# RWKV-7 chunk setup: half of the scaled-key products moved to GpSimd, and the value transposition regrouped into full-width transposes with a new eviction

A Trainium2 kernel in raw Bass, reviewed for correctness before it was run.

## The reference

~~~python
import math
import jax
import jax.numpy as jnp
from jax import lax
import numpy as np
D_MODEL = 1024
BATCH = 1
SEQ = 512
DEPTH = 1
CHUNK = 64
Q_BLOCK = 128
ROPE_THETA = 10000.0
NORM_EPS = 1e-6
DA_HEADS = 4
DA_QK_DIM = 64
DA_V_DIM = 2 * DA_QK_DIM
DA_WIDTH = DA_HEADS * DA_V_DIM
HG_HEADS = 4
HG_DIM = 128
HG_WIDTH = HG_HEADS * HG_DIM
RW_HEADS = 8
RW_DIM = 64
RW_WIDTH = RW_HEADS * RW_DIM
RW_DECAY_LORA = 64
RW_A_LORA = 64
RW_V_LORA = 32
RW_GATE_LORA = 128
RW_GN_EPS = 64e-5
RW_COLS = (RW_WIDTH, RW_WIDTH, RW_WIDTH, RW_DECAY_LORA, RW_A_LORA, RW_GATE_LORA)
RW_SHIFT_WIDTH = sum(RW_COLS)
RW_SPLIT_IDX = tuple(np.cumsum(RW_COLS)[:-1].tolist())
N_BRANCHES = 3
FFN_HIDDEN = -(-8 * D_MODEL // (3 * 256)) * 256
ADA_WIDTH = 6 * D_MODEL
COL_SIZES = (
    2 * DA_HEADS * DA_QK_DIM, 2 * DA_HEADS * DA_QK_DIM, DA_WIDTH,
    HG_WIDTH, HG_WIDTH, HG_WIDTH, HG_WIDTH,
    RW_SHIFT_WIDTH,
    N_BRANCHES * D_MODEL,
)
IN_COLS = sum(COL_SIZES)
SPLIT_IDX = tuple(np.cumsum(COL_SIZES)[:-1].tolist())
kernel_name = "chunk_causal_hybrid_diffattn_hgrn2_rwkv7"
def rms_norm(x, w, eps=NORM_EPS):
    xf = x.astype(jnp.float32)
    y = xf * lax.rsqrt(jnp.mean(xf * xf, axis=-1, keepdims=True) + eps)
    return (y * w.astype(jnp.float32)).astype(x.dtype)
def rope_tables(positions):
    inv_freq = ROPE_THETA ** (-jnp.arange(0, DA_QK_DIM, 2, dtype=jnp.float32) / DA_QK_DIM)
    ang = positions.astype(jnp.float32)[..., None] * inv_freq
    return jnp.cos(ang), jnp.sin(ang)
def apply_rope(x, cos, sin):
    cos = cos[:, :, None, None, :]
    sin = sin[:, :, None, None, :]
    x1, x2 = jnp.split(x, 2, axis=-1)
    return jnp.concatenate([x1 * cos - x2 * sin, x2 * cos + x1 * sin], axis=-1)
def diff_attention(q, k, v, cos, sin, lam_vecs, subln_w, layer_idx):
    Bn, Sn = q.shape[0], q.shape[1]
    q = apply_rope(q.reshape(Bn, Sn, DA_HEADS, 2, DA_QK_DIM).astype(jnp.float32), cos, sin) * (DA_QK_DIM ** -0.5)
    k = apply_rope(k.reshape(Bn, Sn, DA_HEADS, 2, DA_QK_DIM).astype(jnp.float32), cos, sin)
    v = v.reshape(Bn, Sn, DA_HEADS, DA_V_DIM).astype(jnp.float32)
    lam_init = 0.8 - 0.6 * math.exp(-0.3 * layer_idx)
    lv = lam_vecs.astype(jnp.float32)
    lam = jnp.exp(jnp.sum(lv[0] * lv[1])) - jnp.exp(jnp.sum(lv[2] * lv[3])) + lam_init
    outs = []
    for blk in range(Sn // Q_BLOCK):
        start = blk * Q_BLOCK
        end = start + Q_BLOCK
        s = jnp.einsum('bqhme,bkhme->bhmqk', q[:, start:end], k[:, :end])
        q_chunk = (start + jnp.arange(Q_BLOCK)) // CHUNK
        k_chunk = jnp.arange(end) // CHUNK
        allowed = k_chunk[None, :] <= q_chunk[:, None]
        p = jax.nn.softmax(jnp.where(allowed, s, -jnp.inf), axis=-1)
        pd = p[:, :, 0] - lam * p[:, :, 1]
        outs.append(jnp.einsum('bhqk,bkhd->bqhd', pd, v[:, :end]))
    o = jnp.concatenate(outs, axis=1)
    o = rms_norm(o, subln_w) * (1.0 - lam_init)
    return o.reshape(Bn, Sn, DA_WIDTH)
def hgrn2(f_pre, i_in, q_in, g_in, lb, norm_w):
    Bn, Sn = f_pre.shape[0], f_pre.shape[1]
    nc = Sn // CHUNK
    z = f_pre.astype(jnp.float32)
    lb = lb.astype(jnp.float32)
    log_f = jnp.logaddexp(jnp.log(lb), jnp.log1p(-lb) + jax.nn.log_sigmoid(z))
    key = (1.0 - lb) * jax.nn.sigmoid(-z)
    def to_chunks(t):
        return t.astype(jnp.float32).reshape(Bn, nc, CHUNK, HG_HEADS, HG_DIM).transpose(1, 0, 3, 2, 4)
    causal = jnp.tril(jnp.ones((CHUNK, CHUNK), dtype=bool))
    def chunk_step(state, inp):
        qc, kc, vc, lfc = inp
        b = jnp.cumsum(lfc, axis=2)
        rel = jnp.where(causal[:, :, None], b[:, :, :, None, :] - b[:, :, None, :, :], -jnp.inf)
        scores = jnp.einsum('bhqd,bhkd,bhqkd->bhqk', qc, kc, jnp.exp(rel))
        o_intra = jnp.einsum('bhqk,bhkv->bhqv', scores, vc)
        o_inter = jnp.einsum('bhqd,bhdv->bhqv', qc * jnp.exp(b), state)
        b_last = b[:, :, -1:, :]
        new_state = jnp.exp(b_last)[:, :, 0, :, None] * state + jnp.einsum(
            'bhkd,bhkv->bhdv', kc * jnp.exp(b_last - b), vc)
        return new_state, o_intra + o_inter
    s0 = jnp.zeros((Bn, HG_HEADS, HG_DIM, HG_DIM), jnp.float32)
    _, o = lax.scan(chunk_step, s0, (to_chunks(q_in), to_chunks(key), to_chunks(i_in), to_chunks(log_f)))
    o = o.transpose(1, 0, 3, 2, 4).reshape(Bn, Sn, HG_HEADS, HG_DIM)
    g = jax.nn.silu(g_in.astype(jnp.float32)).reshape(Bn, Sn, HG_HEADS, HG_DIM)
    return (rms_norm(o, norm_w) * g).reshape(Bn, Sn, HG_WIDTH)
def rwkv7(u, mu, w0, w2, a0, a2, g2, k_k, k_a, r_k, gn_w, gn_b, v_first, v_res):
    Bn, Sn = u.shape[0], u.shape[1]
    u = u.astype(jnp.float32)
    u_prev = jnp.pad(u, ((0, 0), (1, 0), (0, 0)))[:, :-1]
    u = u + (u_prev - u) * mu
    r, k, v, w_lo, a_lo, g_lo = jnp.split(u, RW_SPLIT_IDX, axis=-1)
    w = -jax.nn.softplus(-(w0 + jnp.tanh(w_lo) @ w2)) - 0.5
    decay = jnp.exp(-jnp.exp(w))
    a = jax.nn.sigmoid(a0 + a_lo @ a2)
    g = jax.nn.sigmoid(g_lo) @ g2
    if v_res is None:
        v_first = v
    else:
        v0, v1, v2 = v_res
        v = v + (v_first - v) * jax.nn.sigmoid(v0 + (v @ v1) @ v2)
    def heads(t):
        return t.reshape(Bn, Sn, RW_HEADS, RW_DIM)
    kk = heads(k * k_k)
    kk = kk * lax.rsqrt(jnp.maximum(jnp.sum(kk * kk, axis=-1, keepdims=True), 1e-24))
    k = k * (1.0 + (a - 1.0) * k_a)
    r_h, k_h, v_h, w_h, a_h = heads(r), heads(k), heads(v), heads(decay), heads(a)
    def step(state, inp):
        r_t, w_t, k_t, v_t, kk_t, a_t = inp
        sa = jnp.einsum('bhvk,bhk->bhv', state, -kk_t)
        state = (state * w_t[:, :, None, :] + sa[..., None] * (kk_t * a_t)[:, :, None, :]
                 + v_t[..., None] * k_t[:, :, None, :])
        return state, jnp.einsum('bhvk,bhk->bhv', state, r_t)
    s0 = jnp.zeros((Bn, RW_HEADS, RW_DIM, RW_DIM), jnp.float32)
    xs = tuple(t.transpose(1, 0, 2, 3) for t in (r_h, w_h, k_h, v_h, kk, a_h))
    _, o = lax.scan(step, s0, xs)
    o = o.transpose(1, 0, 2, 3)
    mean = jnp.mean(o, axis=-1, keepdims=True)
    var = jnp.mean(jnp.square(o - mean), axis=-1, keepdims=True)
    o = (o - mean) * lax.rsqrt(var + RW_GN_EPS) * gn_w.reshape(RW_HEADS, RW_DIM) + gn_b.reshape(RW_HEADS, RW_DIM)
    o = o + jnp.sum(r_h * k_h * r_k, axis=-1, keepdims=True) * v_h
    return o.reshape(Bn, Sn, RW_WIDTH) * g, v_first
def setup_inputs(seed: int = 0) -> dict:
    key = jax.random.key(seed)
    keys = jax.random.split(key, 40)
    counter = [0]
    def nk():
        counter[0] += 1
        return keys[counter[0] - 1]
    def normal(shape, scale):
        return jax.random.normal(nk(), shape, jnp.float32) * scale
    L, D = DEPTH, D_MODEL
    x = normal((BATCH, SEQ, D), 1.0)
    c = normal((BATCH, D), 1.0)
    offset = jax.random.randint(nk(), (BATCH, 1), 0, 1024, dtype=jnp.int32)
    positions = offset + jnp.arange(SEQ, dtype=jnp.int32)[None, :]
    return {
        "x": x,
        "c": c,
        "positions": positions,
        "ada_w": normal((L, D, ADA_WIDTH), 0.5 * D ** -0.5),
        "ada_b": normal((L, ADA_WIDTH), 0.01),
        "norm_mix_w": 1.0 + normal((L, D), 0.05),
        "norm_ffn_w": 1.0 + normal((L, D), 0.05),
        "w_in": normal((L, D, IN_COLS), D ** -0.5),
        "da_lambda": normal((L, 4, DA_QK_DIM), 0.1),
        "da_subln_w": 1.0 + normal((L, DA_V_DIM), 0.05),
        "hg_lb": normal((L, HG_WIDTH), 0.5),
        "hg_norm_w": 1.0 + normal((L, HG_DIM), 0.05),
        "rw_mu": jax.random.uniform(nk(), (L, RW_SHIFT_WIDTH), jnp.float32, 0.0, 1.0),
        "rw_w0": jax.random.uniform(nk(), (L, RW_WIDTH), jnp.float32, -6.0, -1.0),
        "rw_w2": normal((L, RW_DECAY_LORA, RW_WIDTH), RW_DECAY_LORA ** -0.5),
        "rw_a0": normal((L, RW_WIDTH), 0.1),
        "rw_a2": normal((L, RW_A_LORA, RW_WIDTH), RW_A_LORA ** -0.5),
        "rw_g2": normal((L, RW_GATE_LORA, RW_WIDTH), RW_GATE_LORA ** -0.5),
        "rw_k_k": 0.85 + normal((L, RW_WIDTH), 0.05),
        "rw_k_a": 1.0 + normal((L, RW_WIDTH), 0.05),
        "rw_r_k": normal((L, RW_HEADS, RW_DIM), 0.1),
        "rw_gn_w": 1.0 + normal((L, RW_WIDTH), 0.05),
        "rw_gn_b": normal((L, RW_WIDTH), 0.01),
        "rw_v0": normal((L - 1, RW_WIDTH), 0.1),
        "rw_v1": normal((L - 1, RW_WIDTH, RW_V_LORA), RW_WIDTH ** -0.5),
        "rw_v2": normal((L - 1, RW_V_LORA, RW_WIDTH), RW_V_LORA ** -0.5),
        "w_branch_a": normal((L, DA_WIDTH, D), DA_WIDTH ** -0.5),
        "w_branch_b": normal((L, HG_WIDTH, D), HG_WIDTH ** -0.5),
        "w_branch_c": normal((L, RW_WIDTH, D), RW_WIDTH ** -0.5),
        "w_out": normal((L, D, D), D ** -0.5),
        "ffn_w_in": normal((L, D, 2 * FFN_HIDDEN), D ** -0.5),
        "ffn_w_out": normal((L, FFN_HIDDEN, D), FFN_HIDDEN ** -0.5),
        "final_norm_w": 1.0 + normal((D,), 0.05),
    }
def reference(x, c, positions, ada_w, ada_b, norm_mix_w, norm_ffn_w, w_in, da_lambda, da_subln_w,
              hg_lb, hg_norm_w, rw_mu, rw_w0, rw_w2, rw_a0, rw_a2, rw_g2, rw_k_k, rw_k_a, rw_r_k,
              rw_gn_w, rw_gn_b, rw_v0, rw_v1, rw_v2, w_branch_a, w_branch_b, w_branch_c, w_out,
              ffn_w_in, ffn_w_out, final_norm_w):
    dt = x.dtype
    cos, sin = rope_tables(positions)
    lb_all = jnp.cumsum(jax.nn.softmax(hg_lb.astype(jnp.float32), axis=0), axis=0)
    lb_all = lb_all - lb_all[0]
    c_act = jax.nn.silu(c.astype(jnp.float32))
    v_first = None
    for l in range(DEPTH):
        ada = c_act @ ada_w[l].astype(jnp.float32) + ada_b[l].astype(jnp.float32)
        shift1, scale1, gate1, shift2, scale2, gate2 = [t[:, None, :] for t in jnp.split(ada, 6, axis=-1)]
        h = rms_norm(x, norm_mix_w[l]).astype(jnp.float32) * (1.0 + scale1) + shift1
        u = h.astype(dt) @ w_in[l]
        da_q, da_k, da_v, hg_f, hg_i, hg_q, hg_g, rw_u, gates = jnp.split(u, SPLIT_IDX, axis=-1)
        o_a = diff_attention(da_q, da_k, da_v, cos, sin, da_lambda[l], da_subln_w[l], l)
        o_b = hgrn2(hg_f, hg_i, hg_q, hg_g, lb_all[l], hg_norm_w[l])
        v_res = None if l == 0 else (rw_v0[l - 1], rw_v1[l - 1], rw_v2[l - 1])
        o_c, v_first = rwkv7(rw_u, rw_mu[l], rw_w0[l], rw_w2[l], rw_a0[l], rw_a2[l], rw_g2[l],
                             rw_k_k[l], rw_k_a[l], rw_r_k[l], rw_gn_w[l], rw_gn_b[l], v_first, v_res)
        g_a, g_b, g_c = jnp.split(jax.nn.sigmoid(gates.astype(jnp.float32)), N_BRANCHES, axis=-1)
        merged = g_a * (o_a @ w_branch_a[l]) + g_b * (o_b @ w_branch_b[l]) + g_c * (o_c @ w_branch_c[l])
        mix = merged.astype(dt) @ w_out[l]
        x = x + (gate1 * mix).astype(dt)
        h = rms_norm(x, norm_ffn_w[l]).astype(jnp.float32) * (1.0 + scale2) + shift2
        gate_h, up_h = jnp.split(h.astype(dt) @ ffn_w_in[l], 2, axis=-1)
        ffn = (jax.nn.silu(gate_h) * up_h) @ ffn_w_out[l]
        x = x + (gate2 * ffn).astype(dt)
    return rms_norm(x, final_norm_w)
_drawn_inputs = setup_inputs
def setup_inputs(seed=0):
    import zlib
    import numpy as np
    out = dict(_drawn_inputs(seed))
    spreads = {}
    factors = {'ada_b': 4.685,
     'norm_mix_w': 3.206,
     'norm_ffn_w': 11.448,
     'da_lambda': 5.679,
     'da_subln_w': 49.309,
     'hg_norm_w': 29.911,
     'rw_w2': 7.924,
     'rw_a0': 8.0,
     'rw_k_k': 200.0,
     'rw_k_a': 7.813,
     'rw_gn_w': 64.0,
     'rw_gn_b': 200.0}
    for name, (base, spread) in spreads.items():
        noise = np.random.default_rng([zlib.crc32(name.encode()), seed]).standard_normal(out[name].shape)
        drawn = base * np.exp(spread * noise) if base else spread * noise
        out[name] = jnp.asarray(drawn.astype(out[name].dtype))
    for name, factor in factors.items():
        out[name] = (out[name] * factor).astype(out[name].dtype)
    return out
~~~

## The kernel before

This version passed the check below.

Parts that the change does not touch are left out, as marked.

~~~python
from contextlib import ExitStack
import concourse.bass as bass
from concourse import mybir
F32 = mybir.dt.float32
F32R = mybir.dt.float32r
U8 = mybir.dt.uint8
BF16 = mybir.dt.bfloat16
I32 = mybir.dt.int32
ALU = mybir.AluOpType
ACT = mybir.ActivationFunctionType
AX_X = mybir.AxisListType.X
P = 128
D = 1024
T = 512
KC = D // P
TB = T // P
FFN = 2816
EPS = 1e-6
GN_EPS = 64e-5
DECAY = 0.6065306597126334
LAM_INIT = 0.2
TWO_PI = 6.283185307179586
TURN = (6.28125, 0.0019350051879882812, 3.0198680e-07)
ROUND = 12582912.0
LEVELS = 7
RW_LEVELS = 6
BLOCK_MASKS = 5
PAIRS = T // P
DA_Q, DA_K, DA_V, HG_F, HG_I, HG_Q, HG_G, RW_U, GATES = 0, 512, 1024, 1536, 2048, 2560, 3072, 3584, 5376
V_MU, V_W0, V_A0, V_KK, V_KA, V_RK, V_GNW, V_GNB, V_HGN, V_SUB, V_NM, V_NF, V_C, V_ADAB = (
    0, 14, 18, 22, 26, 30, 34, 38, 42, 43, 44, 52, 60, 68)
NVEC = 116
C_ID, C_ONES, C_FREQ, C_EPS, C_GEPS, C_HPI, N_FIRST = 0, 128, 256, 257, 258, 259, 260
C_BLK, C_MASK, C_MA, C_MB, C_ID32, C_PAR, C_SEL, C_SELT = 260, 388, 648, 712, 776, 808, 810, 842
NCONST = C_SELT + 512
LOOP_PLACES = 8
EARLY = [
# ... lines 38 to 48 left out
E_Z, E_HQ, E_HG, E_QK, E_RW, N_EARLY = 0, 4, 8, 12, 32, 52
def e_gates(j):
    return 20 + 6 * j + (8 if j >= 2 else 0)
def early_parts():
# ... lines 53 to 58 left out
    return parts
def stretch(place):
    total = 0
    for number, places in enumerate(EARLY):
# ... lines 63 to 71 left out
ADA = (0, 4, 1, 5, 2, 6, 3, 7) + tuple(range(12, 20)) + tuple(range(8, 12)) + tuple(range(20, 24))
FFN_LATE = 3
COND = 6
LATE_WITH = (0, 0, 2, 2, 2, 2, 2)
RAW = 3
RING = 2
LOG_AND_EXP = 6
DOWN = 6
BANKS = 8
# ... lines 81 to 314 left out
def build(nc, x, ada_w, w_in, wba, wbb, wbc, w_out, f_in, f_out, w2, a2, g2,
# ... lines 316 to 318 left out
    with ExitStack() as ctx:
        def sb(name, shape, dt=F32):
            return ctx.enter_context(nc.sbuf_tensor(name, shape, dt))
# ... lines 322 to 344 left out
        early_out = nc.dram_tensor("early_out", (N_EARLY, P, T), F32, kind="Internal").ap()
# ... lines 346 to 365 left out
        R = at("R", 16, [P, 4, T])
        K = at("K", 24, [P, 4, T])
        V = at("V", 32, [P, 4, T])
        A = at("A", 40, [P, 4, T])
        B = at("B", 48, [P, 4, T])
# ... lines 371 to 386 left out
        AR = at("AR", 0, [P, 4, 8, 2, 64])
        BK = at("BK", 72, [P, 4, 8, 2, 64])
        X = at("X", 16, [P, 8, 32])
        XB = at("XB", 17, [P, 8, 32])
        LX = at("LX", 18, [P, 8, 32])
        XT = [at("XT0", 20, [P, 8, 64]), at("XT1", 22, [P, 8, 64])]
        UV = [at(f"UV{p}", 24 + 4 * p, [P, 2, 4, 2, 64]) for p in range(2)]
        SC = [at(f"SC{p}", 40 + 8 * p, [P, 2, 8, P]) for p in range(2)]
        KBtok = [at(f"KBtok{ab}", 88.25 + 2 * ab, [P, T]) for ab in range(2)]
        rhs_u = at("rhs_u", 92.25, [P, 256])
        M = at("M", 94.25, [P, 4, 64])
# ... lines 398 to 401 left out
        Z = at("Z", 40, [P, 4, T])
# ... lines 403 to 409 left out
        ST = at("ST", 80, [P, TB, 4, P])
        U = at("U", 80, [P, 4, T])
# ... lines 412 to 429 left out
        sg = [at("sg0", 0, [P, 3, 2, T])[:, :, :, :], at("sg1", 48, [P, 3, 2, T])[:, :, :, :]]
        sg += [nc.alloc_sbuf_tensor_at(f"sg{2 + n}", [P, 3, 2, T], F32, offset=place)[:, :, :, :] for n, place in enumerate(h_place)]
        br = [at("br0", 12, [P, 2, T])[:, :, :], at("br1", 72, [P, 2, T])[:, :, :]]
        br += [nc.alloc_sbuf_tensor_at(f"br{2 + n}", [P, 2, T], F32, offset=place + 12 * 1024)[:, :, :]
               for n, place in enumerate(h_place)]
        mg_hi = at("mg_hi", 60, [P, KC, T], F32R)
        mg_lo = at("mg_lo", 76, [P, KC, T], F32R)
# ... lines 437 to 449 left out
        psum = [ctx.enter_context(nc.psum_tensor(f"bank{b}", [P, T], F32)) for b in range(BANKS)]
        bank_full = [ctx.enter_context(nc.semaphore(f"bank{b}_full")) for b in range(BANKS)]
        bank_free = [ctx.enter_context(nc.semaphore(f"bank{b}_free")) for b in range(BANKS)]
        raw_loaded = [ctx.enter_context(nc.semaphore(f"raw{s}_loaded")) for s in range(RAW)]
        def sem(name):
            return ctx.enter_context(nc.semaphore(name))
# ... lines 456 to 500 left out
        s_hg_rstd = sem("hg_rstd")
        s_hg_split = sem("hg_split")
        s_hg_sq = sem("hg_sq")
        s_lam_dot = sem("lam_dot")
        s_lam_exp = sem("lam_exp")
        s_lambda_in = sem("lambda_in")
        s_lora_in = sem("lora_in")
        s_masks = sem("masks")
        s_masks_in = sem("masks_in")
        s_max = sem("max")
        s_merged = sem("merged")
        s_mg_hi = sem("mg_hi")
        s_mg_sum = sem("mg_sum")
        s_normed = sem("normed")
        s_x_normed = sem("x_normed")
        s_panel_hi = sem("panel_hi")
        s_panel_taken = sem("panel_taken")
        s_panel_used = sem("panel_used")
        s_positions_in = sem("positions_in")
        s_roped = sem("roped")
        s_rw_e_bk = sem("rw_e_bk")
        s_rw_e_r = sem("rw_e_r")
        s_rw_factor = sem("rw_factor")
        s_rw_recip = sem("rw_recip")
        s_rw_hi = sem("rw_hi")
        s_rw_k_k = sem("rw_k_k")
        s_rw_kk2 = sem("rw_kk2")
        s_rw_lora = sem("rw_lora")
        s_rw_norm = sem("rw_norm")
        s_rw_norm_hi = sem("rw_norm_hi")
        s_rw_norm_lo = sem("rw_norm_lo")
        s_rw_bonus_hi = sem("rw_bonus_hi")
        s_rw_select = sem("rw_select")
        s_rw_prev = sem("rw_prev")
        s_rw_rkk = sem("rw_rkk")
        s_rw_rstd = sem("rw_rstd")
        s_rw_split = sem("rw_split")
        s_rw_sq = sem("rw_sq")
        s_rw_state = sem("rw_state")
        s_rw_sums = sem("rw_sums")
        s_rw_values = sem("rw_values")
        s_rw_zero = sem("rw_zero")
        s_rw_x = sem("rw_x")
# ... lines 544 to 572 left out
        def freed(*use):
            bank, k = plan.of[use]
            return bank_free[bank], k + 1
        weights = [n for n, (kind, _) in enumerate(panels) if kind == "w"]
        ends = panel_ends()
        assert len(ends) == len(weights)
        first_at = [i for i, (kind, _) in enumerate(panels) if kind == "first"]
        streamed = [i for i, (kind, _) in enumerate(panels) if kind != "first"]
        def taken_by(i):
            return streamed.index(i) + 1
# ... lines 583 to 599 left out
        def loaded(eng, n):
            if n in first_at:
                f = first_at.index(n)
                eng.wait_ge(s_cond_in[f], 16)
                return cond[f % COND][:, :, :].rearrange("p k n -> p (k n)")
            place, uses = raw_place(n)
            eng.wait_ge(raw_loaded[place], 16 * uses)
            a, cols = panels[n][1].shape[1:]
            return raw[:, place, 0:a * cols]
        def spilled(u):
            return s_spilled[u % 2], 16 * (u // 2 + 1)
        def split_by(place):
            number, part, end_ = stretch(place)
            return 8 + 2 * number + min(panels_before(part) + 1, panels_before(end_))
        def bcast(ap, *shape):
# ... lines 615 to 621 left out
        def blocks(tile):
            return tile[:, :, :].rearrange("p a (b t) -> p (a b) t", t=P)
        ident = cst[:, C_ID:C_ID + P]
        causal = cst[:, C_MA:C_MA + P].bitcast(BF16)
        ones = cst[:, C_ONES:C_ONES + P]
        pair_ones = cst[:, C_BLK:C_BLK + P]
        SS_HALF = 92
        SS, RSTD, OM_MU, OM_KA, BLAST, HLAST, MX, RS, LR, NLAM, SUBW, NB, SUM, FAC = (
# ... lines 630 to 634 left out
        HALF = (slice(0, 64), slice(64, 128))
        QUARTER = tuple(slice(32 * q, 32 * q + 32) for q in range(4))
        def chunks(tile):
            return tile[:, :, :].rearrange("p a (c t) -> p (a c) t", t=64)
        O = AR[:, :, :, :, :].rearrange("p a c w t -> p (a c) w t")[:, :, 0, :]
# ... lines 640 to 649 left out
        def _(sp):
            sp.dma_start(vrow[:, :], vecs).then_inc(s_vectors_in, 16)
            sp.dma_start(cst[:, 0:N_FIRST], consts[:, 0:N_FIRST]).then_inc(s_constants_in, 16)
            for tb in range(TB):
                sp.dma_start(x_in[:, tb, :], x[tb * P:tb * P + P, :]).then_inc(s_x_in[tb], 16)
            for n, (kind, src) in enumerate(panels):
                if kind == "first":
                    f = first_at.index(n)
                    if f >= COND:
                        cond_released(sp, f - COND)
                    sp.dma_start(cond[f % COND][:, :, :], src).then_inc(s_cond_in[f], 16)
                    continue
                place = raw_place(n)[0]
                if taken_by(n) > RAW:
                    sp.wait_ge(s_panel_taken, taken_by(n) - RAW)
                if taken_by(n) - RAW == taken_by(weights[in_place]):
                    slot_released(sp, in_place)
                a, cols = src.shape[1:]
                dst = raw[:, place, 0:a * cols].rearrange("p (a n) -> p a n", a=a)
                sp.dma_start(dst, src).then_inc(raw_loaded[place], 16)
            for tb in range(TB):
                for n in range(2):
                    cols_ = slice(n * T, n * T + T)
                    sp.wait_ge(s_y_ready, 2 * tb + n + 1)
                    sp.dma_start(out[tb * P:tb * P + P, cols_], y[:, tb, cols_]).then_inc(s_stored, 16)
            sp.wait_ge(s_stored, 16 * 2 * TB)
        @block.gpsimd
        def _(pool):
            pool.wait_ge(*full("row", 7))
            pool.dma_start(cst[:, N_FIRST:NCONST], consts[:, N_FIRST:NCONST]).then_inc(s_constants_late, 16)
            pool.dma_start(lev_f32[:, :], levels).then_inc(s_masks_in, 16)
            def gate_bias(g):
                pool.dma_start(gate_row[:, g, :], gate_b[3 * D * g + 2 * D:3 * D * g + 3 * D].rearrange(
                    "(a n) -> a n", a=1).to_broadcast([P, D])).then_inc(s_gate_bias_in, 16)
            gate_bias(0)
            pool.dma_start(lora_w[0:64, 0, :], w2).then_inc(s_lora_in, 16)
            pool.dma_start(lora_w[64:128, 0, :], a2).then_inc(s_lora_in, 16)
            pool.dma_start(lora_w[:, 1, :], g2).then_inc(s_lora_in, 16)
            pool.wait_ge(s_masks_in, 16)
            nc.gpsimd.tensor_copy(masks[:, :], lev_f32[:, :]).then_inc(s_masks, 1)
            pool.wait_ge(s_masks, up(s_masks))
            pool.wait_ge(s_constants_late, 16)
            nc.gpsimd.tensor_copy(select[:, :], cst[0:8, C_SELT:C_SELT + T]).then_inc(s_rw_select, 1)
            pool.wait_ge(s_rw_select, up(s_rw_select))
            pool.wait_ge(s_rw_state, 1)
            pool.dma_start(pos_i[:, :], positions.rearrange("(a n) -> a n", a=1).to_broadcast([P, T])
                           ).then_inc(s_positions_in, 16)
            pool.dma_start(lam_in[:, :], lam.rearrange("(a n) -> a n", a=1).to_broadcast([P, 256])
                           ).then_inc(s_lambda_in, 16)
            def reload(dst, u, n, arrived):
                pool.wait_ge(*spilled(u + n - 2))
                pool.wait_ge(*spilled(u + n - 1))
                pool.dma_start(dst, early_out[u:u + n].rearrange("u p t -> p u t")).then_inc(arrived, 16)
            def whole_inverse(n):
                if n >= 2:
                    pool.wait_ge(*full("rw u", n - 2, 1))
                pool.wait_ge(s_rw_xt, (RW_LEVELS - 2) * (n + 1))
                blocks_ = bcast(XB[:, :, :].unsqueeze(2), P, 8, 2, 32)
                own = bcast(cst[:, C_PAR:C_PAR + 2].unsqueeze(1).unsqueeze(3), P, 8, 2, 32)
                nc.gpsimd.tensor_tensor(XT[n % 2][:, :, :].rearrange("p h (b t) -> p h b t", b=2), blocks_, own, ALU.mult)\
                    .then_inc(s_rw_blocks, 1)
                pool.wait_ge(s_rw_blocks, up(s_rw_blocks))
            for c in range(PAIRS):
                if c >= 2:
                    pool.wait_ge(*full("rw o", c - 2))
                for g in range(2):
                    nc.gpsimd.memset(UV[c % 2][HALF[1 - g], :, :, g, :], 0.0).then_inc(s_rw_zero, 1)
                    pool.wait_ge(s_rw_zero, up(s_rw_zero))
                if c:
# ... lines 719 to 738 left out
            reload(qk[:, 1, :, :], E_QK + 4, 4, s_k_in)
            for j, ready in enumerate((("early", E_RW + 7), ("da pt", 4 * TB - 1), ("early", N_EARLY - 1), None)):
                if ready:
                    pool.wait_ge(*full(*ready))
# ... lines 743 to 751 left out
        def _(act):
# ... lines 753 to 757 left out
            def split_hi():
                m = split_next[0]
                split_next[0] += 1
                if m >= len(weights):
                    return
                src = loaded(act, weights[m])
                if freed_by[m] is not None:
                    slot_released(act, freed_by[m])
                elif m == len(weights) - 1:
                    act.wait_ge(*full("ffn", FFN // 256 - 1, 1, 1))
                do(hi_slots[slots[m]][:, 0:src.shape[1]], src, ACT.Copy).then_inc(s_panel_hi, 1)
                act.wait_ge(s_panel_hi, up(s_panel_hi))
            evicted = [0]
            def evict(place):
                for part in early_parts()[:stretch(place)[1]]:
                    u = evicted[0]
                    if part[1] != u or not part[5]:
                        continue
                    evicted[0] += 1
# ... lines 777 to 781 left out
                    act.dma_start(early_out[u], stage[:, u % 2, :]).then_inc(s_spilled[u % 2], 16)
            def early(place):
                evict(place)
                while split_next[0] < split_by(place):
                    split_hi()
            def norm_root(k, tb, src, dst):
                if k:
                    act.wait_ge(s_x1_ready, TB + tb + 1)
                else:
                    act.wait_ge(s_x_in[tb], 16)
                do(dst[:, tb, :], src[:, tb, :], ACT.Square, accum_out=col(SS + tb)).then_inc(s_act_step, 1)
                act.wait_ge(s_act_step, up(s_act_step))
                do(col(RSTD + tb), col(SS + tb), ACT.Sqrt, scale=1.0 / D, bias=cst[:, C_EPS:C_EPS + 1])\
                    .then_inc(s_rms, 1)
                act.wait_ge(s_rms, up(s_rms))
            def norm_scaled(k, tb, src, dst):
                act.wait_ge(s_rstd, TB * k + tb + 1)
                do(dst[:, tb, :], src[:, tb, :], ACT.Copy, scale=col(RSTD + tb)).then_inc(s_normed, 1)
                act.wait_ge(s_normed, up(s_normed))
            def norm(k, tb, src, dst):
                norm_root(k, tb, src, dst)
                norm_scaled(k, tb, src, dst)
# ... lines 804 to 904 left out
            act.wait_ge(s_rw_recip, 1)
            do(norm_hi[:, :], norms[:, :], ACT.Copy).then_inc(s_rw_norm_hi, 1)
            act.wait_ge(s_rw_norm_hi, up(s_rw_norm_hi))
            early(("rw kn", 1))
            act.wait_ge(s_rw_sums, 4)
            do(shifted[:, :, 1:65], chunks(cum), ACT.Exp, scale=-DECAY).then_inc(s_rw_e_r, 1)
            act.wait_ge(s_rw_e_r, up(s_rw_e_r))
            do(col(FAC, 32), chunks(cum)[:, :, 63], ACT.Exp, scale=-DECAY).then_inc(s_rw_factor, 1)
            act.wait_ge(s_rw_factor, up(s_rw_factor))
            do(cum[:, :, :], cum[:, :, :], ACT.Exp, scale=DECAY).then_inc(s_rw_e_bk, 1)
            act.wait_ge(s_rw_e_bk, up(s_rw_e_bk))
            for x_ in range(2):
                early(("rw sums", 0, x_))
            act.wait_ge(*full("rw bonus"))
            do(bonus_hi[:, :], bank_of("rw bonus")[0:8, :], ACT.Copy).then_inc(s_rw_bonus_hi, 1)
            act.wait_ge(s_rw_bonus_hi, up(s_rw_bonus_hi))
            for n, x_ in ((1, 0), (1, 1), (2, 0)):
                early(("rw sums", n, x_))
            def take_values(n):
                act.wait_ge(*full("rw v", n))
                ps = bank_of("rw v", n)
                values = ps[:, :].rearrange("p (s h t) -> p s h t", s=2, h=4)
                do(UV[n % 2][HALF[0], :, :, 0, :], values[HALF[0]], ACT.Copy).then_inc(s_rw_values, 1)
                act.wait_ge(s_rw_values, up(s_rw_values))
                do(UV[n % 2][HALF[1], :, :, 1, :], values[HALF[1]], ACT.Copy).then_inc(free_sem("rw v", n), 1)
                act.wait_ge(*freed("rw v", n))
            def take_t(n, i):
                act.wait_ge(*full("rw t", n, i))
                do(LX[:, :, :], by_block(bank_of("rw t", n, i)), ACT.Copy).then_inc(free_sem("rw t", n, i), 1)
                act.wait_ge(*freed("rw t", n, i))
            def take_keys(c, ab):
                act.wait_ge(*full("rw kb", c, ab))
                do(KBtok[ab][:, :], bank_of("rw kb", c, ab)[:, :], ACT.Copy).then_inc(free_sem("rw kb", c, ab), 1)
                act.wait_ge(*freed("rw kb", c, ab))
            def take_r(c, ab):
                act.wait_ge(*full("rw r", c, ab))
                do(rhs_u[:, :], bank_of("rw r", c, ab)[:, 0:256], ACT.Copy, scale=-1.0).then_inc(free_sem("rw r", c, ab), 1)
                act.wait_ge(*freed("rw r", c, ab))
            def take_u(c, ab):
                act.wait_ge(*full("rw u", c, ab))
                new = bank_of("rw u", c, ab)[:, 0:256].rearrange("p (h t) -> p h t", h=4)
                do(UV[c % 2][HALF[1], ab, :, 0, :], new[HALF[1]], ACT.Copy).then_inc(s_rw_values, 1)
                act.wait_ge(s_rw_values, up(s_rw_values))
                do(UV[c % 2][HALF[0], ab, :, 1, :], new[HALF[0]], ACT.Copy).then_inc(free_sem("rw u", c, ab), 1)
                act.wait_ge(*freed("rw u", c, ab))
            def take_o(c):
# ... lines 951 to 1005 left out
            act.wait_ge(*freed("rw mean", 3))
            do(chunks(epi), O, ACT.Square).then_inc(s_rw_sq, 1)
            act.wait_ge(s_rw_sq, up(s_rw_sq))
            early("rw var")
# ... lines 1010 to 1070 left out
            for ab, rows in enumerate(HALF):
                do(ST[rows, :, :, 64 * ab:64 * ab + 64], near[rows, :, :, :], ACT.Copy).then_inc(s_hg_near, 1)
                act.wait_ge(s_hg_near, up(s_hg_near))
            do(ST[HALF[1], :, :, 0:64].rearrange("p c h t -> p (c h) t"),
               bcast(cst[HALF[1], C_ONES:C_ONES + 64].unsqueeze(1), 64, 16, 64), ACT.Copy, scale=0.0).then_inc(s_hg_near, 1)
            act.wait_ge(s_hg_near, up(s_hg_near))
            for half in range(2):
# ... lines 1078 to 1236 left out
        def _(dve):
# ... lines 1238 to 1247 left out
            def ada_sum(n, i):
# ... lines 1249 to 1251 left out
                for k in range(KC):
                    acc = ada_acc[:, ada_slot(n), k % 2, :]
                    if k < 2:
                        ts(acc, src[:, k, :], ca[:, k:k + 1], ALU.mult).then_inc(s_ada_step, 1)
                        step = up(s_ada_step)
                    elif k < KC - 1:
                        dve.wait_ge(s_ada_step, step - 1)
                        stt(acc, src[:, k, :], ca[:, k:k + 1], acc, ALU.mult, ALU.add).then_inc(s_ada_step, 1)
                        step = up(s_ada_step)
                    else:
                        dve.wait_ge(s_ada_step, step)
                        stt(acc, src[:, k, :], ca[:, k:k + 1], acc, ALU.mult, ALU.add).then_inc(s_panel_taken, 1)
                        dve.wait_ge(s_panel_taken, up(s_panel_taken))
                        even = ada_acc[:, ada_slot(n), 0, :]
# ... lines 1266 to 1299 left out
            def late_sum(i):
                ada_sum(ADA[8 + taken[0]], i)
                taken[0] += 1
            def early(place):
                while split_next[0] < split_by(place):
                    take_panel()
# ... lines 1306 to 1354 left out
            def low_first_half():
                hi, lo, src = (tile[:, 0:1024] for tile in (hi_slots[slots[split_next[0]]], lo_slots[slots[split_next[0]]],
                                                            loaded(dve, weights[split_next[0]])))
                dve.wait_ge(s_first_hi, split_next[0] + 1)
                tt(lo, src, hi.bitcast(F32), ALU.subtract).then_inc(s_first_low, 1)
                dve.wait_ge(s_first_low, up(s_first_low))
            def low_rest():
# ... lines 1362 to 1365 left out
                dve.wait_ge(s_panel_hi, m + 1)
                tt(lo, src, hi.bitcast(F32), ALU.subtract).then_inc(s_panel_taken, 1)
                dve.wait_ge(s_panel_taken, up(s_panel_taken))
            conditioned(0)
# ... lines 1370 to 1414 left out
            for c in range(4):
                dve.wait_ge(*freed("rw w", c))
                v.tensor_tensor_scan(cum[:, c, :], restart[:, :], decay[:, c, :], 0.0, ALU.mult, ALU.add)\
                    .then_inc(s_rw_sums, 1)
                dve.wait_ge(s_rw_sums, up(s_rw_sums))
# ... lines 1420 to 1429 left out
            def bonus_product(c):
                stt(decay[:, c, :], R[:, c, :], vc[:, V_RK + c:V_RK + c + 1], K[:, c, :], ALU.mult, ALU.mult)\
                    .then_inc(s_rw_rkk, 1)
                dve.wait_ge(s_rw_rkk, up(s_rw_rkk))
            bonus_product(0)
            bonus_product(1)
# ... lines 1436 to 1447 left out
                tt(A[:, c, :], A[:, c, :], bank_of("rw kn", c)[:, :], ALU.mult).then_inc(free_sem("rw kn", c), 1)
                dve.wait_ge(*freed("rw kn", c))
            for x_ in range(2):
                early(("rw sums", 0, x_))
            tt(B[:, :, :], A[:, :, :], B[:, :, :], ALU.mult).then_inc(s_dve_step, 1)
            dve.wait_ge(s_dve_step, up(s_dve_step))
            queries = AR[:, :, :, :, :].rearrange("p a c w t -> p (a c) w t")
            dve.wait_ge(s_rw_e_r, 1)
            tt(queries[:, :, 0, :], chunks(A), shifted[:, :, 0:64], ALU.mult).then_inc(s_dve_step, 1)
            dve.wait_ge(s_dve_step, up(s_dve_step))
            tt(queries[:, :, 1, :], chunks(R), shifted[:, :, 1:65], ALU.mult).then_inc(s_dve_step, 1)
            dve.wait_ge(s_dve_step, up(s_dve_step))
            for x_ in range(2):
                early(("rw sums", 1, x_))
            dve.wait_ge(*full("rw bonus"))
            dve.wait_ge(s_rw_bonus_hi, 1)
            tt(bonus_lo[:, :], bank_of("rw bonus")[0:8, :], bonus_hi[:, :].bitcast(F32), ALU.subtract)\
                .then_inc(free_sem("rw bonus"), 1)
            dve.wait_ge(*freed("rw bonus"))
            dve.wait_ge(s_rw_e_bk, 1)
            keys = BK[:, :, :, :, :].rearrange("p a c w t -> p (a c) w t")
            for src, place in ((K, 0), (B, 1)):
                for g, rows in enumerate(HALF):
                    tt(keys[rows, :, place ^ g, :], chunks(src)[rows], chunks(cum)[rows], ALU.mult).then_inc(s_dve_step, 1)
                    dve.wait_ge(s_dve_step, up(s_dve_step))
            early(("rw sums", 2, 0))
            dve.wait_ge(s_rw_factor, 1)
            dve.wait_ge(s_masks, 1)
            v.memset(M[:, :, :], 0.0).then_inc(s_rw_state, 1)
            dve.wait_ge(s_rw_state, up(s_rw_state))
            def four(ap):
                return ap.rearrange("p (h t) -> p h t", h=4)
            def lmask(i, rows=slice(0, P)):
                return bcast(lev32[rows, i, :].unsqueeze(1), rows.stop - rows.start, 8, 32)
            def angles(x_):
                dst = ang[:, x_, :]
                if x_:
                    dve.wait_ge(s_positions_in, 16)
                    v.tensor_copy(ang[:, 2, :], pos_i[:, :]).then_inc(s_dve_step, 1)
                    dve.wait_ge(s_dve_step, up(s_dve_step))
                    ts(ang[:, 2, :], ang[:, 2, :], cst[:, C_FREQ:C_FREQ + 1], ALU.mult).then_inc(s_dve_step, 1)
                    dve.wait_ge(s_dve_step, up(s_dve_step))
                ts(turns[:, :], ang[:, 2, :], 1.0 / TWO_PI, ALU.mult, 0.0 if x_ else 0.25, ALU.add)\
                    .then_inc(s_dve_step, 1)
                dve.wait_ge(s_dve_step, up(s_dve_step))
                ts(turns[:, :], turns[:, :], ROUND, ALU.add).then_inc(s_dve_step, 1)
# ... lines 1494 to 1508 left out
            def begin_inverse(n):
                v.tensor_copy(XB[:, :, :], id8).then_inc(s_dve_step, 1)
                dve.wait_ge(s_dve_step, up(s_dve_step))
                for ab in range(2):
                    for g in range(2):
# ... lines 1514 to 1518 left out
                        dve.wait_ge(*freed("rw sc", n, ab, g))
                for q, rows in enumerate(QUARTER):
                    own, g = slice(32 * (q % 2), 32 * (q % 2) + 32), 1 - q // 2
                    v.copy_predicated(XB[rows, :, :], lmask(0, rows), SC[n % 2][rows, g, :, own]).then_inc(s_rw_first, 1)
                    dve.wait_ge(s_rw_first, up(s_rw_first))
                v.transpose(X[:, :, :], XB[:, :, :]).then_inc(s_rw_x, 1)
# ... lines 1525 to 1605 left out
            dve.wait_ge(s_rw_rstd, 1)
            tt(O, O, chunks(epi), ALU.mult).then_inc(s_dve_step, 1)
            dve.wait_ge(s_dve_step, up(s_dve_step))
            for c in range(4):
# ... lines 1610 to 1613 left out
            early("rw past")
            tt(O, O, chunks(epi2), ALU.add).then_inc(s_dve_step, 1)
            dve.wait_ge(s_dve_step, up(s_dve_step))
            for c in range(4):
# ... lines 1618 to 1879 left out
        def _(pe):
# ... lines 1881 to 1962 left out
            early_slot = [0]
            def early(place):
                inputs = {"h": (hhi, hlo), "rw": (oc_hi, oc_lo)}
                number, at, _ = stretch(place)
# ... lines 1967 to 1992 left out
            def unit_part(slot, n, tiles, kcs):
                for kc in kcs:
                    pe.wait_ge(s_h_lo, kc + 1)
                    for m, ps in enumerate(tiles):
                        at_ = slice(256 * kc + P * m, 256 * kc + P * m + P)
                        last = split3(ps[:, :], (hi_slots[slot][:, at_], lo_slots[slot][:, at_]),
# ... lines 1999 to 2007 left out
            def constants_alone(count):
                for _ in range(count):
                    mm(units[0][0][:, 0:256], ident, cst[:, 0:256])
            constants_alone(16)
            pe.wait_ge(s_ca_wide, 1)
# ... lines 2013 to 2070 left out
            pe.wait_ge(s_rw_select, 1)
            pe.wait_ge(s_rw_norm_lo, 1)
            for c in range(4):
                if c == 2:
                    early("rw kn mid")
                ps = begin("rw kn", c)
                mm(ps[:, :], select[:, P * c:P * c + P], norm_hi[:, :], True, False)
                end(mm(ps[:, :], select[:, P * c:P * c + P], norm_lo[:, :], False, True), "rw kn", c)
            for x_ in range(2):
                early(("rw sums", 0, x_))
            pe.wait_ge(s_rw_rkk, 4)
            ps = begin("rw bonus")
            for c in range(4):
                last = mm(ps[0:8, :], cst[:, C_SEL + 8 * c:C_SEL + 8 * c + 8], decay[:, c, :], c == 0, c == 3)
            end(last, "rw bonus")
            for n, x_ in ((1, 0), (1, 1), (2, 0)):
                early(("rw sums", n, x_))
            def rows64(tile, g, hl, chunk):
                return tile[HALF[g], hl, chunk, :, :].rearrange("p w t -> p (w t)")
            def values_by_token(n):
                ps = begin("rw v", n)
                for ab in range(2):
                    for hl in range(4):
                        for g, rows in enumerate(HALF):
                            last = mm(ps[rows, 256 * ab + 64 * hl:256 * ab + 64 * hl + 64],
                                      V[rows, hl, n * P + 64 * ab:n * P + 64 * ab + 64], ident[rows, rows])
                end(last, "rw v", n)
            def start_inverse(n):
                for ab in range(2):
                    ps = [begin("rw sc", n, ab, g) for g in range(2)]
                    for hl in range(4):
                        for g in range(2):
                            last = mm(ps[g][:, P * hl:P * hl + P], rows64(BK, g, hl, 2 * n + ab), rows64(AR, g, hl, 2 * n + ab))
                            if hl == 3:
                                end(last, "rw sc", n, ab, g)
            def level_t(n, i):
                if i == 1:
                    pe.wait_ge(s_rw_x, n + 1)
                else:
                    pe.wait_ge(*freed("rw p", n, i - 1))
                ps = begin("rw t", n, i)
                for item in range(8):
                    cols_ = slice(32 * item, 32 * item + 32)
                    if i < RW_LEVELS - 1:
                        for q, rows in enumerate(QUARTER):
                            own, g = slice(32 * (q % 2), 32 * (q % 2) + 32), 1 - q // 2
                            last = mm(ps[rows, cols_], SC[n % 2][rows, g, item, own], X[rows, item, :])
                        continue
                    for half in range(2):
# ... lines 2120 to 2122 left out
            def level_p(n, i):
# ... lines 2124 to 2126 left out
                if i < RW_LEVELS - 1:
                    ps = begin("rw p", n, i)
                    for head in range(8):
                        for rows in QUARTER:
                            last = mm(ps[rows, 32 * head:32 * head + 32], XB[rows, head, :], LX[rows, head, :])
                    end(last, "rw p", n, i)
                    return
# ... lines 2134 to 2139 left out
            def keys_by_token(c, ab):
                ps = begin("rw kb", c, ab)
                for hl in range(4):
                    last = t.transpose(ps[:, hl * P:hl * P + P],
                                       BK[:, hl, 2 * c + ab, :, :].rearrange("p w t -> p (w t)"), ident)
                end(last, "rw kb", c, ab)
            def head_cols(hl, g):
                return slice(P * hl + 64 * g, P * hl + 64 * g + 64)
            def read_values(c, ab):
# ... lines 2149 to 2153 left out
                for hl in range(4):
                    for g in range(2):
                        mm(ps[HALF[1 - g], 64 * hl:64 * hl + 64], SC[c % 2][:, g, 4 * ab + hl, 0:64], UV[c % 2][:, ab, hl, g, :],
                           hl == 0, False)
            def read_state(c, ab):
                ps = bank_of("rw r", c, ab)
                pe.wait_ge(s_rw_state, 2 * c + ab + 1)
                for hl in range(4):
                    for g in range(2):
                        last = mm(ps[HALF[1 - g], 64 * hl:64 * hl + 64], AR[HALF[g], hl, 2 * c + ab, 0, :], M[HALF[g], hl, :],
                                  False, True)
                end(last, "rw r", c, ab)
            def out_cols(hl, ab):
                return slice(P * hl + 64 * ab, P * hl + 64 * ab + 64)
            def out_state(c, ab):
                ps = bank_of("rw o", c) if ab else begin("rw o", c)
                for hl in range(4):
                    for g in range(2):
                        mm(ps[HALF[g], out_cols(hl, ab)], M[HALF[g], hl, :], AR[HALF[g], hl, 2 * c + ab, 1, :],
                           ab == 0 and hl == 0, False)
            def out_chunk(c, ab):
                ps = bank_of("rw o", c)
                for hl in range(4):
                    for g in range(2):
                        last = mm(ps[HALF[g], out_cols(hl, ab)], UV[c % 2][:, ab, hl, g, :],
                                  SC[c % 2][:, g, 4 * ab + hl, 64:128], False, True)
                if ab:
                    end(last, "rw o", c)
            def new_values(c, ab):
# ... lines 2183 to 2186 left out
                for hl in range(4):
                    for g in range(2):
                        rows, cols_ = HALF[1 - g], slice(64 * hl, 64 * hl + 64)
                        last = mm(ps[rows, cols_], XT[c % 2][rows, 4 * ab + hl, :], rhs_u[rows, cols_])
                end(last, "rw u", c, ab)
            def write_state(c, ab):
                pe.wait_ge(*freed("rw u", c, ab))
                pe.wait_ge(*freed("rw kb", c, ab))
                ps = begin("rw m", c, ab)
                for hl in range(4):
                    for g in range(2):
                        last = mm(ps[HALF[g], 64 * hl:64 * hl + 64], KBtok[ab][:, head_cols(hl, g)], UV[c % 2][:, ab, hl, g, :])
                end(last, "rw m", c, ab)
            def last_levels(n, fourth, between, fifth):
                early(fourth)
                level_t(n, 4)
                if n + 1 < PAIRS:
                    values_by_token(n + 1)
                early(between)
                level_p(n, 4)
                early(fifth)
                level_t(n, 5)
                for ab in range(1 if n == PAIRS - 1 else 2):
                    keys_by_token(n, ab)
                level_p(n, 5)
            pe.wait_ge(s_rw_state, 1)
            values_by_token(0)
            start_inverse(0)
            early("rw pro")
            for i in range(1, 4):
                level_t(0, i)
                early(("rw first", i))
                level_p(0, i)
                if i < 3:
                    early(("rw lev", i))
            last_levels(0, ("rw lev", 3), ("rw lev", 4), ("rw lev", 5))
            for c in range(PAIRS - 1):
                n = c + 1
                start_inverse(n)
                early(("rw loop", c, 0))
                read_values(c, 0)
                read_state(c, 0)
                out_state(c, 0)
                early(("rw loop", c, 1))
                new_values(c, 0)
                level_t(n, 1)
                early(("rw loop", c, 2))
                write_state(c, 0)
# ... lines 2235 to 2490 left out
def constants():
# ... lines 2492 to 2504 left out
    ONE, FAR = 0x3F803F80, 0xF180F180
# ... lines 2506 to 2524 left out
def kernel(**inputs):
# ... lines 2526 to 2543 left out
    aps = [nc.dram_tensor(f"in_{k}", v.shape, mybir.dt.from_np(v.dtype), kind="ExternalInput").ap()
           for k, v in arrays.items()]
    aps.append(nc.dram_tensor("out_x", (T, D), F32, kind="ExternalOutput").ap())
# ... lines 2547 to 2550 left out
~~~

## The change

The change shortens the Vector engine's path into the RWKV-7 chunk loop. GpSimd now forms the `K * cum` half of `BK`, while the Vector engine forms only the `B * cum` half. A new semaphore `s_rw_keys` tells TensorE when the GpSimd half is ready. `values_by_token` replaces 16 small matmuls per pair with four 128x128 transposes, and `take_values` scatters the result into the same places of `UV` with four ScalarE copies.

~~~diff
--- before.py
+++ after.py
@@ -518,8 +518,9 @@
         s_panel_used = sem("panel_used")
         s_positions_in = sem("positions_in")
         s_roped = sem("roped")
         s_rw_e_bk = sem("rw_e_bk")
+        s_rw_keys = sem("rw_keys")
         s_rw_e_r = sem("rw_e_r")
         s_rw_factor = sem("rw_factor")
         s_rw_recip = sem("rw_recip")
         s_rw_hi = sem("rw_hi")
@@ -690,8 +691,15 @@
             pool.wait_ge(s_masks, up(s_masks))
             pool.wait_ge(s_constants_late, 16)
             nc.gpsimd.tensor_copy(select[:, :], cst[0:8, C_SELT:C_SELT + T]).then_inc(s_rw_select, 1)
             pool.wait_ge(s_rw_select, up(s_rw_select))
+            pool.wait_ge(s_rw_e_bk, 1)
+            pool.wait_ge(s_rw_rkk, 4)
+            pool.wait_ge(*full("rw bonus"))
+            keys = BK[:, :, :, :, :].rearrange("p a c w t -> p (a c) w t")
+            for g, rows in enumerate(HALF):
+                nc.gpsimd.tensor_tensor(keys[rows, :, g, :], chunks(K)[rows], chunks(cum)[rows], ALU.mult).then_inc(s_rw_keys, 1)
+                pool.wait_ge(s_rw_keys, up(s_rw_keys))
             pool.wait_ge(s_rw_state, 1)
             pool.dma_start(pos_i[:, :], positions.rearrange("(a n) -> a n", a=1).to_broadcast([P, T])
                            ).then_inc(s_positions_in, 16)
             pool.dma_start(lam_in[:, :], lam.rearrange("(a n) -> a n", a=1).to_broadcast([P, 256])
@@ -922,12 +930,16 @@
                 early(("rw sums", n, x_))
             def take_values(n):
                 act.wait_ge(*full("rw v", n))
                 ps = bank_of("rw v", n)
-                values = ps[:, :].rearrange("p (s h t) -> p s h t", s=2, h=4)
-                do(UV[n % 2][HALF[0], :, :, 0, :], values[HALF[0]], ACT.Copy).then_inc(s_rw_values, 1)
-                act.wait_ge(s_rw_values, up(s_rw_values))
-                do(UV[n % 2][HALF[1], :, :, 1, :], values[HALF[1]], ACT.Copy).then_inc(free_sem("rw v", n), 1)
+                values = ps[:, :].rearrange("p (h g t) -> p h g t", h=4, g=2)
+                for ab in range(2):
+                    for g in range(2):
+                        last = ab == 1 and g == 1
+                        do(UV[n % 2][HALF[g], ab, :, g, :], values[HALF[ab], :, g, :], ACT.Copy)\
+                            .then_inc(free_sem("rw v", n) if last else s_rw_values, 1)
+                        if not last:
+                            act.wait_ge(s_rw_values, up(s_rw_values))
                 act.wait_ge(*freed("rw v", n))
             def take_t(n, i):
                 act.wait_ge(*full("rw t", n, i))
                 do(LX[:, :, :], by_block(bank_of("rw t", n, i)), ACT.Copy).then_inc(free_sem("rw t", n, i), 1)
@@ -1465,12 +1477,11 @@
                 .then_inc(free_sem("rw bonus"), 1)
             dve.wait_ge(*freed("rw bonus"))
             dve.wait_ge(s_rw_e_bk, 1)
             keys = BK[:, :, :, :, :].rearrange("p a c w t -> p (a c) w t")
-            for src, place in ((K, 0), (B, 1)):
-                for g, rows in enumerate(HALF):
-                    tt(keys[rows, :, place ^ g, :], chunks(src)[rows], chunks(cum)[rows], ALU.mult).then_inc(s_dve_step, 1)
-                    dve.wait_ge(s_dve_step, up(s_dve_step))
+            for g, rows in enumerate(HALF):
+                tt(keys[rows, :, 1 - g, :], chunks(B)[rows], chunks(cum)[rows], ALU.mult).then_inc(s_dve_step, 1)
+                dve.wait_ge(s_dve_step, up(s_dve_step))
             early(("rw sums", 2, 0))
             dve.wait_ge(s_rw_factor, 1)
             dve.wait_ge(s_masks, 1)
             v.memset(M[:, :, :], 0.0).then_inc(s_rw_state, 1)
@@ -2088,13 +2099,10 @@
             def rows64(tile, g, hl, chunk):
                 return tile[HALF[g], hl, chunk, :, :].rearrange("p w t -> p (w t)")
             def values_by_token(n):
                 ps = begin("rw v", n)
-                for ab in range(2):
-                    for hl in range(4):
-                        for g, rows in enumerate(HALF):
-                            last = mm(ps[rows, 256 * ab + 64 * hl:256 * ab + 64 * hl + 64],
-                                      V[rows, hl, n * P + 64 * ab:n * P + 64 * ab + 64], ident[rows, rows])
+                for hl in range(4):
+                    last = t.transpose(ps[:, hl * P:hl * P + P], V[:, hl, n * P:n * P + P], ident)
                 end(last, "rw v", n)
             def start_inverse(n):
                 for ab in range(2):
                     ps = [begin("rw sc", n, ab, g) for g in range(2)]
@@ -2209,8 +2217,9 @@
                 for ab in range(1 if n == PAIRS - 1 else 2):
                     keys_by_token(n, ab)
                 level_p(n, 5)
             pe.wait_ge(s_rw_state, 1)
+            pe.wait_ge(s_rw_keys, 2)
             values_by_token(0)
             start_inverse(0)
             early("rw pro")
             for i in range(1, 4):
~~~

## The check

The check is the build for the chip, then a run in the instruction-level simulator with its race detector on. The run must end, and the outputs must be finite and agree with the reference within bounds. The ways it can end:

A. it passes
B. a data race: two accesses to the same memory (SBUF, PSUM or DRAM) that nothing orders, a PSUM bank conflict among them
C. a semaphore race: a wait that different increments can meet, or an increment or clear that is not ordered with a wait and can change what the wait sees
D. deadlock or hang: instructions wait on each other for ever, whether the build finds the cycle, the simulator stops, or the run times out
E. NaN or inf turns up in an output or on the way
F. wrong values: finite, but they differ from the reference by more than the check allows
G. a read of memory that was never written or still holds another tile's data, or an access out of bounds
H. the build refuses the kernel: no space, an operand or instruction that the hardware rules do not allow, or a check of the builder such as low-precision accumulation
I. the chip stops the program with an error

## The review, before the run

**BK writes on GpSimd against older users of those bytes (least trusted).** `BK` covers 72 to 88 KiB of the shared region, which setup tiles used before it. In the old code the Vector engine wrote all of `BK`. Program order with its step waits therefore put those writes after the `queries` products, which read `shifted[:, :, 0:64]` and `shifted[:, :, 1:65]`.

The GpSimd writes now wait only for `s_rw_e_bk` 1, `s_rw_rkk` 4 and `full("rw bonus")`.
- `s_rw_e_bk` covers ScalarE's exponentials.
- `s_rw_rkk` covers the Vector engine up to the fourth `bonus_product`.
- `full("rw bonus")` covers TensorE's reads of `decay`.

None of them covers what the Vector engine does next: `A *= rw kn`, `B = A*B` and both `queries` products. TensorE can finish the bonus while those products still run.

The question is where `shifted` lies, since its declaration is left out. It is [128, 32, 65] fp32, or 8.125 KiB. `R` to `B` fill 16 to 56 KiB, and `AR` (0 to 16) is the products' output. `cum` must lie outside `BK`, because it is read while `BK` is written. `cum` and `shifted` together need 16.125 KiB, but only 16 KiB lies between 56 and 72.

The loop tiles then start at the odd offset 88.25, which fits an 8.125 KiB tile placed at 80. A `shifted` inside `BK` was safe under Vector program order. It is a write-after-read race once GpSimd writes.

**cum against M.** `v.memset(M...)` at 94.25 KiB no longer follows the `K * cum` read, because the Vector engine never waits on `s_rw_keys`. If `cum` reached 94.25 KiB this would also race. The `pos_i` load held behind `s_rw_state` makes 56 to 72 KiB likelier for `cum`.

**K against UV.** `UV` (24 to 32 KiB) lies on `K`. GpSimd's memsets follow its own `s_rw_keys` waits. ScalarE's first `take_values` needs `full("rw v", 0)`, and TensorE issues that only after `pe.wait_ge(s_rw_keys, 2)`. Safe.

**Two writers of BK.** The old `place ^ g` put `K` at slot g and `B` at 1-g. The new code has GpSimd at `g` and the Vector engine at `1 - g`, so the bytes are disjoint. TensorE waits on `s_rw_state` 1 for the Vector half and `s_rw_keys` 2 for the other. Both counts are exact.

**Counts.** `s_rw_keys` rises twice. `take_values` raises `s_rw_values` three times, each with its own `up()`, and the bank's free semaphore once, on the last copy. `take_u` uses the running count. A hard-coded wait on `s_rw_values` in lines not shown is possible but unlikely.

**Deadlock.** TensorE's bonus needs `s_rw_select`, which GpSimd raises before its new waits. The position load comes later and nothing before the bonus needs it. No cycle is visible.

**Layout of values.** The transpose gives PSUM[64ab+t, 128hl+64g+v]. `values[HALF[ab], :, g, :]` goes to `UV[HALF[g], ab, :, g, :]`, with both sides [64, 4, 64], the same destination as before. When ab differs from g the copy moves between partition halves. Input and output have separate start partitions at 0 and 64, so this should be legal.

**PSUM.** Four fp32 transposes fill one 2 KiB bank with no accumulation, as `keys_by_token` already does. ScalarE waits for the full signal, and GpSimd touches no PSUM.

**Numerics.** The fp32 products are unchanged, and a transpose copies values. `K` is final once `s_rw_rkk` reaches 4.

The counts and layouts close. What stays open is the implicit Vector order that GpSimd does not inherit.

A 35%, B 52%, C 2%, D 3%, E 1%, F 3%, G 1%, H 3%, I 0%.

Forecast: B

## The result

The version failed with a data race.

~~~text
RaceCondition: Single-core race (core 0)
WRITE(BK_87) without proper synchronization with prior op READ(shifted_81) which is DVE instruction #192, but this WRITE is only synchronized with DVE instructions through #184.
Prior Instruction I-2741 : DVE TensorTensor wait:S[dve_step]>=14 out=[dt.float32@AR_86_set+64:[[4096, 128], [128, 32], [1, 64]]] in=[dt.float32@R_65_set:[[2048, 128], [1, 2048]], dt.float32@shifted_81_set+1:[[2080, 128], [65, 32], [1, 64]]] op=AluOpType.mult  update:S[dve_step]++1
Current Instruction I-405 :  PL TensorTensor wait:S[bank1_full]>=12 out=[dt.float32@BK_87_set:[[4096, 64], [128, 32], [1, 64]]] in=[dt.float32@K_66_set:[[2048, 64], [1, 2048]], dt.float32@cum_82_set:[[2048, 64], [1, 2048]]] op=AluOpType.mult  update:S[rw_keys]++1
Prior Instruction Traceback:
  File
~~~

## The repair

A later version passed the same check. Against the failing version:

~~~diff
--- before.py
+++ after.py
@@ -514,18 +514,19 @@
         s_normed = sem("normed")
         s_x_normed = sem("x_normed")
         s_panel_hi = sem("panel_hi")
         s_panel_taken = sem("panel_taken")
         s_panel_used = sem("panel_used")
         s_positions_in = sem("positions_in")
         s_roped = sem("roped")
         s_rw_e_bk = sem("rw_e_bk")
         s_rw_keys = sem("rw_keys")
+        s_rw_queries = sem("rw_queries")
         s_rw_e_r = sem("rw_e_r")
         s_rw_factor = sem("rw_factor")
         s_rw_recip = sem("rw_recip")
         s_rw_hi = sem("rw_hi")
         s_rw_k_k = sem("rw_k_k")
         s_rw_kk2 = sem("rw_kk2")
         s_rw_lora = sem("rw_lora")
         s_rw_norm = sem("rw_norm")
         s_rw_norm_hi = sem("rw_norm_hi")
@@ -687,19 +688,19 @@
             pool.dma_start(lora_w[64:128, 0, :], a2).then_inc(s_lora_in, 16)
             pool.dma_start(lora_w[:, 1, :], g2).then_inc(s_lora_in, 16)
             pool.wait_ge(s_masks_in, 16)
             nc.gpsimd.tensor_copy(masks[:, :], lev_f32[:, :]).then_inc(s_masks, 1)
             pool.wait_ge(s_masks, up(s_masks))
             pool.wait_ge(s_constants_late, 16)
             nc.gpsimd.tensor_copy(select[:, :], cst[0:8, C_SELT:C_SELT + T]).then_inc(s_rw_select, 1)
             pool.wait_ge(s_rw_select, up(s_rw_select))
             pool.wait_ge(s_rw_e_bk, 1)
-            pool.wait_ge(s_rw_rkk, 4)
+            pool.wait_ge(s_rw_queries, 1)
             pool.wait_ge(*full("rw bonus"))
             keys = BK[:, :, :, :, :].rearrange("p a c w t -> p (a c) w t")
             for g, rows in enumerate(HALF):
                 nc.gpsimd.tensor_tensor(keys[rows, :, g, :], chunks(K)[rows], chunks(cum)[rows], ALU.mult).then_inc(s_rw_keys, 1)
                 pool.wait_ge(s_rw_keys, up(s_rw_keys))
             pool.wait_ge(s_rw_state, 1)
             pool.dma_start(pos_i[:, :], positions.rearrange("(a n) -> a n", a=1).to_broadcast([P, T])
                            ).then_inc(s_positions_in, 16)
             pool.dma_start(lam_in[:, :], lam.rearrange("(a n) -> a n", a=1).to_broadcast([P, 256])
@@ -1461,35 +1462,36 @@
                 dve.wait_ge(*freed("rw kn", c))
             for x_ in range(2):
                 early(("rw sums", 0, x_))
             tt(B[:, :, :], A[:, :, :], B[:, :, :], ALU.mult).then_inc(s_dve_step, 1)
             dve.wait_ge(s_dve_step, up(s_dve_step))
             queries = AR[:, :, :, :, :].rearrange("p a c w t -> p (a c) w t")
             dve.wait_ge(s_rw_e_r, 1)
             tt(queries[:, :, 0, :], chunks(A), shifted[:, :, 0:64], ALU.mult).then_inc(s_dve_step, 1)
             dve.wait_ge(s_dve_step, up(s_dve_step))
-            tt(queries[:, :, 1, :], chunks(R), shifted[:, :, 1:65], ALU.mult).then_inc(s_dve_step, 1)
-            dve.wait_ge(s_dve_step, up(s_dve_step))
+            tt(queries[:, :, 1, :], chunks(R), shifted[:, :, 1:65], ALU.mult).then_inc(s_rw_queries, 1)
+            dve.wait_ge(s_rw_queries, up(s_rw_queries))
             for x_ in range(2):
                 early(("rw sums", 1, x_))
             dve.wait_ge(*full("rw bonus"))
             dve.wait_ge(s_rw_bonus_hi, 1)
             tt(bonus_lo[:, :], bank_of("rw bonus")[0:8, :], bonus_hi[:, :].bitcast(F32), ALU.subtract)\
                 .then_inc(free_sem("rw bonus"), 1)
             dve.wait_ge(*freed("rw bonus"))
             dve.wait_ge(s_rw_e_bk, 1)
             keys = BK[:, :, :, :, :].rearrange("p a c w t -> p (a c) w t")
             for g, rows in enumerate(HALF):
                 tt(keys[rows, :, 1 - g, :], chunks(B)[rows], chunks(cum)[rows], ALU.mult).then_inc(s_dve_step, 1)
                 dve.wait_ge(s_dve_step, up(s_dve_step))
             early(("rw sums", 2, 0))
             dve.wait_ge(s_rw_factor, 1)
             dve.wait_ge(s_masks, 1)
+            dve.wait_ge(s_rw_keys, 2)
             v.memset(M[:, :, :], 0.0).then_inc(s_rw_state, 1)
             dve.wait_ge(s_rw_state, up(s_rw_state))
             def four(ap):
                 return ap.rearrange("p (h t) -> p h t", h=4)
             def lmask(i, rows=slice(0, P)):
                 return bcast(lev32[rows, i, :].unsqueeze(1), rows.stop - rows.start, 8, 32)
             def angles(x_):
                 dst = ang[:, x_, :]
                 if x_:
~~~

## Which parts matter

Each of these was run through the same check:

- only the part of the repair at lines 523 to 523 (from `s_rw_e_r = sem("rw_e_r")`) of the failing version: failed with a data race, as before
- only the part of the repair at lines 1487 to 1487 (from `v.memset(M[:, :, :], 0.0).then_inc(s_rw_state, 1)`) of the failing version: failed with a data race, as before
- the repair without its part at lines 696 to 696 (from `pool.wait_ge(s_rw_rkk, 4)`) of the failing version: failed with a data race, as before
- the repair without its part at lines 1470 to 1471 (from `tt(queries[:, :, 1, :], chunks(R), shifted[:, :, 1:65], ALU.mult).then`) of the failing version: deadlocked ("DeadlockException: Deadlock detected! / simulate(): machine quiescent with 11 timeline(s) still parked — deadlock: /   core 0 I-226: parked on SemWait { wait: SyncWait { sync_type: semaphore, id: 187, ant_name: Some("panel_taken"), wait_mode: sem_ge_imm, wait_value: Some(24), wait_reg: None }, receive_overhead_ns: 0 }")
- the repair without its part at lines 1487 to 1487 (from `v.memset(M[:, :, :], 0.0).then_inc(s_rw_state, 1)`) of the failing version: failed with a data race ("RaceCondition: Single-core race (core 0) / WRITE(M_100) without proper synchronization with prior op READ(cum_82) which is Pool instruction #14, but this WRITE is only synchronized with Pool instructions through #12. / Prior Instruction I-405 :  PL TensorTensor wait:S[bank1_full]>=12 out=[dt.float32@BK_87_set:[[4096, 64], [128, 32], [1, 64]]] in=[dt.float32@K_66_set:[[2048, 64], [1, 2048]], dt.float32@cum_82_set:[[2048, 64], [1, 2048]]] op=AluOpType.mult  update:S[rw_keys]++1")

## Why

**The fault.** `shifted` and `BK` share SBUF bytes. The tool's report of `WRITE(BK_87)` against `READ(shifted_81)` shows the overlap, although the declarations of `shifted` and `cum` are left out above.

In the old kernel the Vector engine wrote all of `BK`, after its two `queries` products that read `shifted`. Its own program order and step waits kept read before write. The change moved the `K * cum` half to GpSimd, where that order does not exist.

GpSimd's three waits do not replace it:
- `pool.wait_ge(s_rw_e_bk, 1)` is met by ScalarE's exponentials, whose printed waits do not involve the `queries` products.
- `pool.wait_ge(s_rw_rkk, 4)` is met by the four `bonus_product` calls.
- `pool.wait_ge(*full("rw bonus"))` is met by TensorE, which waits for `s_rw_rkk` 4 before those matmuls and has no printed wait there for the `queries` products.

After its bonus products the Vector engine still has `tt(B[:, :, :], ...)` and both `queries` products to run. The tool names the second of these, the one that reads `shifted[:, :, 1:65]`, as DVE #192. GpSimd's knowledge of that engine ends at #184. Nothing orders the first GpSimd product, I-405, behind the read.

**A second race behind the first.** The `M` memset overlaps `cum`, which GpSimd still reads. Formerly the memset followed `K * cum` in the Vector engine's own order. With `dve.wait_ge(s_rw_keys, 2)` left out of the repair, the run failed on `WRITE(M_100)` against `READ(cum_82)`, with I-405 as the reader. The first report had hidden it.

**The repair.** The increment of `s_rw_queries` sits on the second `queries` product. The Vector engine waits for the first product before it issues the second, so a value of 1 covers both reads of `shifted`. GpSimd's wait for it orders the `BK` write. The dropped `s_rw_rkk` wait loses nothing, since `full("rw bonus")` already stands behind TensorE's wait for `s_rw_rkk` 4. The wait for `s_rw_keys` 2 before the memset orders both GpSimd products ahead of the `M` write. These are real orderings, so they cure the races rather than silence the check.

**What the part runs decide.**
- The declaration alone, or the `M` wait alone, left a data race as before.
- The repair without the changed GpSimd wait also failed with a data race as before.
- Without the changed `queries` line the run deadlocked. GpSimd waits for `s_rw_queries` 1 ahead of its products, and nothing raises it. The Vector engine then waits for `s_rw_keys` 2 just before the memset. TensorE waits for `s_rw_state` 1, which that memset raises, ahead of its own `s_rw_keys` wait. The reported park on `panel_taken` 24 is one of 11 and looks like a consequence, since the loops that advance panels have stopped.
- Without the `M` wait the second race appears.

So the wait and increment pair and the `M` wait are each needed. The declaration only makes the name exist (leaving it out was not run).

The regrouped `values_by_token`, the new `take_values` and `pe.wait_ge(s_rw_keys, 2)` are untouched by the repair and have no part in the fault.

**Not settled.** The evidence does not give the exact addresses of `shifted` and `cum`, which instructions are DVE #184 and Pool #12, or whether the run's values were in fact damaged. Keeping the `s_rw_rkk` wait beside the new one was not run.

## On a chip

It could do harm on a chip: GpSimd could overwrite `shifted` before the Vector engine reads it, giving wrong `AR` entries, and the `M` memset could zero part of `cum` while GpSimd still reads it. This rests on the Trainium skill's "Trainium Architecture — The Big Picture", which says engines run in parallel and are ordered only by semaphores, and on the overlaps the tool reports. How often the timing would go wrong is not shown, as no chip run is given.

## The review in hindsight

The review was right in letter and in cause. The deciding step was to list what each GpSimd wait covers, set it against what the Vector engine does next ("None of them covers what the Vector engine does next"), and then infer from sizes that `shifted` could lie inside `BK`. The tool named exactly that pair, with the second `queries` product as the reader.

There is one real flaw. On `cum` against `M` the review saw that the Vector engine no longer waits for the `K * cum` read, then discounted it: "The `pos_i` load held behind `s_rw_state` makes 56 to 72 KiB likelier for `cum`." That was a guess about a declaration that is left out, and the run without the `M` wait shows that `cum` does overlap `M`. The review's own size argument did not support that guess. With `shifted` at 80, `cum` did not have to lie below 72, and 8 KiB starting just past `shifted` would reach `M` at 94.25. The lost order was visible in the printed code whatever the address, so this place deserved to stand as a second open suspicion.

## What to carry to other kernels

When an instruction moves to another engine, list everything its old program order protected, in both directions: earlier and later accesses to the bytes it writes, earlier and later writes to the bytes it reads, and, in PSUM, earlier and later accesses to the same bank and 32-partition quadrant, reads included. Include tiles with other names that share the addresses. For each such pair check that a semaphore wait, direct or through other engines, stands behind the completion of the earlier access itself, because a wait on an earlier milestone of that engine does not cover what it issues afterwards. Each race report printed here names one race, so a cure for the first may uncover a second from the same move.
